# A change to a kernel

A Trainium2 kernel in Tile. Each change is traced through the code before it is run; then its result is given, and at the end why.

## The inputs

From the reference program:

~~~python
D_MODEL = 1024
BATCH = 1
SEQ = 2048
DEPTH = 1
CHUNK = 64
EPS = 1e-6
HEAD_DV = 64
MIX_W = D_MODEL
RET_W = MIX_W // 4
GLA_W = MIX_W // 4
HG_W = MIX_W - RET_W - GLA_W
RET_HEADS = RET_W // HEAD_DV
HG_HEADS = HG_W // HEAD_DV
GLA_HEADS = GLA_W // HEAD_DV
RET_DK = 64
HG_DK = 64
GLA_DK = HEAD_DV // 2
RET_KW = RET_HEADS * RET_DK
HG_FD = HG_HEADS * HG_DK
GLA_KW = GLA_HEADS * GLA_DK
GLA_RANK = 16
GLA_GATE_NORM = 16.0
ROPE_BASE = 10000.0
D_FF = 256 * ((8 * D_MODEL // 3 + 255) // 256)
CONV_W = 3
IN_SIZES = (RET_KW, RET_KW, RET_W, RET_W,
            HG_FD, HG_FD, HG_W, HG_W,
            GLA_KW, GLA_KW, GLA_W, GLA_W, GLA_RANK)
N_IN = sum(IN_SIZES)
kernel_name = "hybrid_ret_hgrn2_gla_convffn_adaln"
_drawn_inputs = setup_inputs
def setup_inputs(seed: int = 0) -> dict:
    key = jax.random.key(seed)
    ks = jax.random.split(key, 15)
    f32 = jnp.float32
    def nrm(k, shape, s):
        return jax.random.normal(k, shape, f32) * s
    return {
        "x": nrm(ks[0], (BATCH, SEQ, D_MODEL), 1.0),
        "c": nrm(ks[1], (BATCH, D_MODEL), 1.0),
        "w_in": nrm(ks[2], (DEPTH, D_MODEL, N_IN), D_MODEL ** -0.5),
        "w_gla_up": nrm(ks[3], (DEPTH, GLA_RANK, GLA_KW), GLA_RANK ** -0.5),
        "b_gla": nrm(ks[4], (DEPTH, GLA_KW), 0.01),
        "lb_logits": nrm(ks[5], (DEPTH, HG_FD), 0.5),
        "head_gain": 1.0 + nrm(ks[6], (DEPTH, MIX_W), 0.02),
        "w_out": nrm(ks[7], (DEPTH, MIX_W, D_MODEL), MIX_W ** -0.5),
        "w_ada": nrm(ks[8], (DEPTH, D_MODEL, 6 * D_MODEL), 0.5 * D_MODEL ** -0.5),
        "b_ada": nrm(ks[9], (DEPTH, 6 * D_MODEL), 0.01),
        "w_up": nrm(ks[10], (DEPTH, D_MODEL, 2 * D_FF), D_MODEL ** -0.5),
        "conv_w": nrm(ks[11], (DEPTH, CONV_W, 2 * D_FF), CONV_W ** -0.5),
        "conv_b": nrm(ks[12], (DEPTH, 2 * D_FF), 0.01),
        "w_down": nrm(ks[13], (DEPTH, D_FF, D_MODEL), D_FF ** -0.5),
        "final_gain": 1.0 + nrm(ks[14], (D_MODEL,), 0.02),
    }
def setup_inputs(seed=0):
    import zlib
    import numpy as np
    out = dict(_drawn_inputs(seed))
    spreads = {}
    factors = {'b_gla': 25.135,
     'head_gain': 71.122,
     'b_ada': 4.607,
     'conv_b': 106.994,
     'final_gain': 22.307}
    for name, (base, spread) in spreads.items():
        noise = np.random.default_rng([zlib.crc32(name.encode()), seed]).standard_normal(out[name].shape)
        drawn = base * np.exp(spread * noise) if base else spread * noise
        out[name] = __import__('jax').numpy.asarray(drawn.astype(out[name].dtype))
    for name, factor in factors.items():
        out[name] = (out[name] * factor).astype(out[name].dtype)
    return out
~~~

## The kernel

This version passes the check below. Parts that the changes do not touch are left out, as marked.

~~~python
import heapq
import math
from contextlib import ExitStack
import concourse.bass as bass
import concourse.tile as tile
from concourse import mybir
from concourse._compat import with_exitstack
F32 = mybir.dt.float32
F32R = mybir.dt.float32r
I32 = mybir.dt.int32
U32 = mybir.dt.uint32
AF = mybir.ActivationFunctionType
ALU = mybir.AluOpType
PSUM = bass.MemoryType.PSUM
P = 128
D = 1024
SEQ = 2048
KD = D // P
TB = 512
NB = SEQ // TB
NCH = TB // P
NCHUNK = SEQ // P
NS = NCH + 1
NTE, NTL = 6, 2
DFF = 2816
NF = DFF // P
EPS = 1e-6
FCH = [2] * 11
NSB = 2
SB = 2 * TB
ORDER = [("h", 0), ("g", 0), ("h", 1), ("h", 2), ("h", 3), ("r", 0), ("r", 1)]
KTILES = [t for kind, u in ORDER for t in {"h": [2 + u], "g": [6, 7], "r": [u]}[kind]]
V_BADA, V_BGLA, V_LB, V_HG, V_CW, V_CB, V_FG, NV = 0, 48, 49, 53, 61, 193, 237, 245
C_ID, C_CAUS, C_QD, C_KD, C_GC, C_ONE, C_SELH, C_SELG, NC_ = 0, 128, 256, 260, 264, 266, 267, 269, 273
MAGIC = float(0x5F3759DF)
NA4 = 8
NRAW = 2
HOT = 600
CHAIN = 400
M512, M256, MF, ML, MT, MO, MS = 0.227, 0.12, 0.224, 0.5, 0.44, 1.7, 0.85
LEVEL_GAP = (3.2, 4.2)
POST_GAP = 12.0
class Clock:
    def __init__(self):
        self.t, self.n, self.due, self.line, self.busy = 0.0, 0, [], [], False
    def at(self, us, fn):
        heapq.heappush(self.due, (self.t + us, self.n, fn))
        self.n += 1
    def _next(self):
        t, _, fn = heapq.heappop(self.due)
        self.t = max(self.t, t)
        fn()
    def adv(self, us):
        self.t += us
        while self.due and self.due[0][0] <= self.t:
            self._next()
    def until(self, done):
        while not done():
            self._next()
    def chain(self, gen, us):
        def step():
            for gap in gen:
                if gap is None:
                    self.busy = False
                    self._start()
                else:
                    self.at(gap, step)
                    return
        self.line.append((self.t + us, step))
        self._start()
    def _start(self):
        if not self.busy and self.line:
            self.busy = True
            t, step = self.line.pop(0)
            self.at(max(0.0, t - self.t), step)
@with_exitstack
def trunk(ctx, tc, xT, vecs, cvec, cst, rope, msk, wada, win, walow, wgla, wout, wup, wdown, out):
    nc = tc.nc
    pc = ctx.enter_context(tc.tile_pool(name="const", bufs=1))
    pdr = ctx.enter_context(tc.tile_pool(name="scratch", bufs=1, space=bass.MemoryType.DRAM))
    sb = lambda n, b: ctx.enter_context(tc.tile_pool(name=n, bufs=b))
    ph = sb("h", 1)
    pa = sb("a4", NA4)
    pw = sb("w", 3)
    pt = sb("tmp", 1)
    px = sb("x", 1)
    mix = ctx.enter_context(ExitStack())
    pu = mix.enter_context(tc.tile_pool(name="unit", bufs=2))
    p1 = mix.enter_context(tc.tile_pool(name="const1", bufs=1))
    pp = ctx.enter_context(tc.tile_pool(name="ps", bufs=1, space=PSUM))
    clock = Clock()
    adv = clock.adv
    def acc_ps(name):
        return pp.tile([P, 512], F32, tag="acc", name=name, bufs=4)
    def lev_ps(name):
        return pp.tile([P, 512], F32, tag="lev", name=name, bufs=2)
    def tiled(out, lhs, rhs, start=True, stop=True):
        for g in range(0, P, 32):
            T.matmul(out[g:g + 32], lhs[:, g:g + 32], rhs(g) if callable(rhs) else rhs, start=start, stop=stop)
    early_ps = acc_ps
    def late_ps(name):
        return pp.tile([P, 512], F32, tag="late", name=name, bufs=2)
    def tmp(name, shape=(P, 512)):
        return pt.tile(list(shape), F32, tag="te", name=name, bufs=NTE)
    def late(name):
        return pt.tile([P, 512], F32, tag="tl", name=name, bufs=NTL)
    def small(name, n=8):
        return pc.tile([P, n], F32, tag="sm", name=name, bufs=8)
    V, S, G, T = nc.vector, nc.scalar, nc.gpsimd, nc.tensor
    vec = pc.tile([P, 117], F32, tag="vec", name="vec")
    nc.sync.dma_start(vec[:], vecs[:, 0:117])
    c_all = pc.tile([P, NC_], F32, tag="cst", name="c_all")
    m_all = p1.tile([P, 5, 16], U32, tag="msk", name="m_all")
# ... lines 114 to 119 left out
    def newton(x, y, n):
        V.tensor_scalar(y[:].bitcast(I32), x[:].bitcast(I32), -0.5, MAGIC, op0=ALU.mult, op1=ALU.add)
        a = small("nw", n)
        for _ in range(3):
            V.scalar_tensor_tensor(a[:], y[:], -0.5, y[:], op0=ALU.mult, op1=ALU.mult)
            V.tensor_tensor(a[:], a[:], x[:], op=ALU.mult)
            V.scalar_tensor_tensor(y[:], a[:], 1.5, y[:], op0=ALU.add, op1=ALU.mult)
    oml = p1.tile([P, 4], F32, tag="oml", name="oml")
    lb = p1.tile([P, 4], F32, tag="lb", name="lb")
# ... lines 129 to 137 left out
    c_act = pa.tile([P, D], F32, tag="a4k", name="c_act")
    c_row = pt.tile([KD, P], F32, tag="te", name="c_row", bufs=NTE)
    nc.sync.dma_start(c_row[:], cvec.rearrange("o (k p) -> (o k) p", p=P))
    mod = pc.tile([P, 48], F32, tag="mod", name="mod")
# ... lines 142 to 144 left out
    def ada_load(m, early):
        if early:
            raw = pa.tile([P, D], F32, tag="a4k", name=f"wada{m}")
        else:
            raw = pw.tile([P, D], F32, tag="wraw", name=f"wada{m}", bufs=NRAW)
        nc.sync.dma_start(raw[:], wada[m])
        return raw
    def ada(m, raw=None):
        if raw is None:
            raw = ada_load(m, False)
        V.tensor_tensor_reduce(raw[:], raw[:], c_act[:], 1.0, bada1[:, m:m + 1], op0=ALU.mult, op1=ALU.add,
                               accum_out=mod[:, m:m + 1])
    SH1, SC1, G1, SH2, SC2, G2 = (mod[:, i * 8:i * 8 + 8] for i in range(6))
    kept = {}
    def keep(key, t):
        kept[key] = pdr.tile([P, 1024], F32, tag=f"kept{key}", name=f"kept{key}")
        nc.sync.dma_start(kept[key][:], t.bitcast(F32))
    later = []
    def ada_next():
        m = later.pop(0) if later else None
        if m is not None:
            ada(m)
    def piece(src, name, key, both=False, ahead=50, tags=(("whi", 3), ("wlo", 3))):
        ada_next()
        with tc.high_priority(offset=ahead):
            hi, lo = (pw.tile([P, 1024], F32R, tag=t, name=n + name, bufs=bufs) for n, (t, bufs) in zip("hl", tags))
# ... lines 171 to 174 left out
            raw = pw.tile([P, 1024], F32, tag="wraw", name="r" + name, bufs=NRAW)
# ... lines 176 to 185 left out
    def split3(ps, lhs, rhs, first, last, more=False):
        T.matmul(ps, lhs[0], rhs[0], start=first, stop=False, skip_group_check=more)
        T.matmul(ps, lhs[0], rhs[1], start=False, stop=False, skip_group_check=more)
        T.matmul(ps, lhs[1], rhs[0], start=False, stop=last, skip_group_check=more)
    h = [None] * KD
    HALVES = [slice(0, TB // 2), slice(TB // 2, TB)]
    ready = {}
    def cf_gemm(name, i, parts=(slice(0, TB),)):
        if name in ready:
            return ready.pop(name)
        hi, lo = piece(win[i], name, f"i{i}")
        ps = acc_ps("ps" + name)
        for ts in parts:
            for k in range(KD):
                sl = slice(k * P, (k + 1) * P)
                split3(ps[:, ts], (hi[:, sl], lo[:, sl]), (h[k][:, 0, ts], h[k][:, 1, ts]), k == 0, k == KD - 1)
                adv(3 * M512)
        return ps
    def tf_gemm(name, i):
        if name in ready:
            return ready.pop(name)
        pss = [acc_ps(f"ps{name}_{j}") for j in range(NCH // 2)]
        for half in range(2):
            hi, lo = piece(win[i + half], f"{name}_{half}", f"i{i + half}")
            for c in range(NCH):
                o = pss[c // 2][:, (c % 2) * 256:(c % 2) * 256 + 256]
                for kk in range(4):
                    k = half * 4 + kk
                    sl = slice(kk * 256, (kk + 1) * 256)
                    cs = slice(c * P, (c + 1) * P)
# ... lines 216 to 220 left out
    def tf512(name, i):
        pss = [acc_ps(f"ps{name}_{c}") for c in range(NCH)]
        for q4 in range(4):
            half, sub = q4 // 2, q4 % 2
            src = win[i + half:i + half + 3:2][:, :, sub * 512:(sub + 1) * 512].rearrange("a p n -> p a n")
            ada_next()
            with tc.high_priority(offset=50):
                raw = pw.tile([P, 2, 512], F32, tag="wraw", name=f"r{name}_{q4}", bufs=NRAW)
                nc.sync.dma_start(raw[:], src)
                hi = pw.tile([P, 2, 512], F32R, tag="whi", name=f"h{name}_{q4}")
                lo = pw.tile([P, 2, 512], F32R, tag="wlo", name=f"l{name}_{q4}")
# ... lines 232 to 239 left out
            for c in range(NCH):
                cs = slice(c * P, (c + 1) * P)
                for kk in range(2):
                    k = half * 4 + sub * 2 + kk
                    sl = slice(kk * 256, (kk + 1) * 256)
                    split3(pss[c][:].rearrange("p (a n) -> p a n", a=2), (h[k][:, 0, cs], h[k][:, 1, cs]),
                           (hi[:, :, sl], lo[:, :, sl]), k == 0, k == KD - 1)
                    adv(3 * M512)
        return pss
    def rstd(acc, name, bc, then, bank=None, gap=4.5):
        bank = bank or late_ps
        def first():
            p = bank("ss" + name)
            for c in range(NCH):
                tiled(p[:, c:c + 1], acc[:, c * P:(c + 1) * P], ones)
            x, r = small("ms" + name, NCH), small("rs" + name, NCH)
            with tc.high_priority(offset=CHAIN):
                V.tensor_scalar(x[:], p[:, 0:NCH], 1.0 / D, EPS, op0=ALU.mult, op1=ALU.add)
                newton(x, r, NCH)
            clock.at(gap, lambda: second(r))
        def second(r):
            p = bank("bc" + name)
            for c in range(NCH):
                T.matmul(p[:, c * P:(c + 1) * P], r[:, c:c + 1].to_broadcast([P, P]), ident, start=True, stop=True)
            S.copy(bc, p[:])
            then()
        return first
    def sumsq(acc, x, k, name, sl=slice(0, TB), first=None, room=None):
        if k == 0 if first is None else first:
            S.activation(acc[:, sl], x[:, sl], AF.Square)
        else:
            sq = (room or late)(f"sq{name}{k}")
            S.activation(sq[:, sl], x[:, sl], AF.Square)
            V.tensor_tensor(acc[:, sl], acc[:, sl], sq[:, sl], op=ALU.add)
    def new_acc(name):
        return px.tile([P, TB], F32, tag="ssacc", name="sa" + name, bufs=1)
    def scaled(t, bc, k):
        V.scalar_tensor_tensor(t, t, SC1[:, k:k + 1], bc, op0=ALU.mult, op1=ALU.mult)
    def high(t, k, name):
        h[k] = ph.tile([P, 2, TB], F32R, tag="h", name=f"ha{name}{k}", bufs=8)
        S.activation(h[k][:, 0, :], t, AF.Identity, bias=SH1[:, k:k + 1])
    def low(t, k):
        V.scalar_tensor_tensor(h[k][:, 1, :], t, SH1[:, k:k + 1], h[k][:, 0, :], op0=ALU.add, op1=ALU.subtract)
# ... lines 283 to 285 left out
    def x_tile(name, k):
        if k % 2 == 0:
            pair[0] = px.tile([P, SB], F32, tag="xy", name=name, bufs=4)
        return pair[0][:, (k % 2) * TB:(k % 2 + 1) * TB]
    pair = [None]
    def new_bc1(b):
        return px.tile([P, TB], F32, tag="bc1", name=f"bc1_{b}", bufs=1)
    def startup():
# ... lines 294 to 298 left out
        def weight(name, i):
            if name in "fq":
                raw = pw.tile([P, 1024], F32, tag="wraw", name="r" + name, bufs=NRAW)
            else:
                raw = p1.tile([P, 1024], F32, tag="qbd", name="r" + name, bufs=3)
            nc.sync.dma_start(raw[:], win[i])
            if name == "v1":
                t = [pa.tile([P, 1024], F32R, tag="a4k", name=n + name) for n in "hl"]
            else:
                t = [pw.tile([P, 1024], F32R, tag="w" + n, name=n[0] + name) for n in ("hi", "lo")]
            W[name] = [*t, raw, i]
        def cast(name):
            S.copy(W[name][0][:], W[name][2][:])
        def low_part(name):
            hi, lo, raw, i = W[name]
            V.tensor_tensor(lo[:], raw[:], hi[:], op=ALU.subtract)
        halves = {}
        def low_sum(name, j):
            hi, lo, raw, i = W[name]
            sl = slice(j * 512, (j + 1) * 512)
            ps = halves[name, j] = lev_ps(f"low{name}{j}")
            T.matmul(ps[:], ident, raw[:, sl], start=True, stop=False)
            T.matmul(ps[:], minus[:], hi[:, sl], start=False, stop=True)
        def low_out(name, j):
            S.copy(W[name][1][:, j * 512:(j + 1) * 512], halves.pop((name, j))[:])
        def cond(m):
            ada(m, raws.pop(m))
        def load(*ms):
            for m in ms:
                raws[m] = ada_load(m, True)
# ... lines 329 to 343 left out
        minus = pt.tile([P, P], F32R, tag="te", name="minus", bufs=NTE)
        acc = new_acc("n1_0")
# ... lines 346 to 384 left out
        def flush():
            for q in list(pending):
                if (q[0] if q[0] in "fq" else f"v{q[1] // 4}") in parts[q[2]]:
                    pending.remove(q)
                    put(*q)
# ... lines 390 to 422 left out
    def norm1_stat(b):
        acc = new_acc(f"n1_{b}")
        for k in range(KD):
            x = tmp(f"x{b}_{k}")
            nc.sync.dma_start(x[:], xT[b, :, k, :])
            sumsq(acc, x, k, f"n1_{b}_")
        bc1[b] = new_bc1(b)
        clock.at(22.0, rstd(acc, f"n1_{b}", bc1[b][:], lambda: done.add(("n1", b)), gap=14.0))
    def norm1_h(b):
        clock.until(lambda: ("n1", b) in done)
        for k in range(KD):
            t = tmp(f"xn{b}_{k}")
            nc.sync.dma_start(t[:], xT[b, :, k, :])
            scaled(t[:], bc1[b][:], k)
            high(t[:], k, f"{b}_")
            low(t[:], k)
    def new_qbd(name, n=64):
        q = p1.tile([P, 2, TB], F32, tag="qbd", name="qb" + name, bufs=3)
        for r0 in range(0, P, n):
            G.memset(q[r0:r0 + n, 1 - r0 // n % 2, :], 0.0)
        return q
    states = [p1.tile([P, NS, P], F32, tag=f"S{i}", name=f"S{i}") for i in range(7)]
    for st in states:
        G.memset(st[:], 0.0)
    def tok_tiles(name):
        return (pu.tile([P, NCH, P], F32, tag="v", name="v" + name, bufs=3),
                pu.tile([P, NCH, P], F32, tag="sg", name="sg" + name, bufs=3))
    def tok_evac(vsg, pss):
        v, sg = vsg
        for j, ps in enumerate(pss):
            p3 = ps[:].rearrange("p (c n) -> p c n", n=256)
            c2 = slice(2 * j, 2 * j + 2)
            S.copy(v[:, c2, :], p3[:, :, 0:P])
            S.activation(sg[:, c2, :], p3[:, :, P:256], AF.Sigmoid)
            V.tensor_tensor(sg[:, c2, :], sg[:, c2, :], p3[:, :, P:256], op=ALU.mult)
    def tok_evac4(vsg, pss, at):
        v, sg = vsg
        for c, ps in enumerate(pss):
            gate = ps[:, at + P:at + 256]
            S.copy(v[:, c, :], ps[:, at:at + P])
            S.activation(sg[:, c, :], gate, AF.Sigmoid)
            V.tensor_tensor(sg[:, c, :], sg[:, c, :], gate, op=ALU.mult)
    def post(o, sg, name):
        o8 = o[:].rearrange("p c (h e) -> p (c h) e", e=64)
        sq = late("osq" + name)
        S.activation(sq[:], o[:].rearrange("p c e -> p (c e)"), AF.Square)
        ms = small("oms" + name)
        V.tensor_reduce(ms[:], sq[:].rearrange("p (a e) -> p a e", e=64), axis=mybir.AxisListType.X, op=ALU.add)
        V.tensor_scalar(ms[:], ms[:], 1.0 / 64, EPS, op0=ALU.mult, op1=ALU.add)
        rs = small("ors" + name)
        newton(ms, rs, 8)
        V.tensor_tensor(o8, o8, rs[:].unsqueeze(2).to_broadcast([P, 8, 64]), op=ALU.mult)
        V.tensor_tensor(o[:], o[:], sg[:], op=ALU.mult)
    def transposed(b, pos, o, name):
        ps = late_ps("oT" + name)
        for c in range(NCH):
            T.transpose(ps[:, c * P:(c + 1) * P], o[:, c, :], ident)
        oT = pa.tile([P, 2, TB], F32R, tag="a4k", name="oT" + name)
        g = vec[:, V_HG + pos:V_HG + pos + 1]
        S.activation(oT[:, 0, :], ps[:], AF.Copy, scale=g)
        V.scalar_tensor_tensor(oT[:, 1, :], ps[:], g, oT[:, 0, :], op0=ALU.mult, op1=ALU.subtract)
        oTs[b][pos] = oT
    def attn_out(name, b, attn, v, qn, Sst):
        ps = late_ps("o" + name)
        for c in range(NCH):
            oc = ps[:, c * P:(c + 1) * P]
            inter = not (b == 0 and c == 0)
            if inter:
                tiled(oc, qn[:, c * P:(c + 1) * P], Sst[:, (b * NCH + c) % NS, :], stop=False)
            for hh in range(2):
                at, col = attn[hh]
                tiled(oc[:, hh * 64:hh * 64 + 64], at[:, (c * 2 + col) * P:(c * 2 + col + 1) * P],
                      v[:, c, hh * 64:hh * 64 + 64], start=not inter, stop=hh == 1 or not inter)
        return ps
    def carry(b, Sst, ps, decay):
        for c in range(NCH):
            for r0 in (0, 64):
                rs = slice(r0, r0 + 64)
                dst, u = Sst[rs, (b * NCH + c + 1) % NS, rs], ps[rs, c * 64:c * 64 + 64]
                if b == 0 and c == 0:
                    V.tensor_copy(dst, u)
                elif c < NCH - 1 or b < NB - 1:
                    V.scalar_tensor_tensor(dst, Sst[rs, (b * NCH + c) % NS, rs], decay(rs, c), u, op0=ALU.mult, op1=ALU.add)
    LEVELS = [1, 2, 4, 8, 16, 32, 64]
    EOFF = {2: 0, 4: 256, 8: 384, 16: 448, 32: 480, 64: 496, 128: 504}
    def decays(f, e):
        cur, tree = f[:], []
        for s in LEVELS:
            ev = cur.rearrange("p (n t) -> p n t", t=2)
            tree.append(ev)
            nn = TB // (2 * s)
            cur = e[:, EOFF[2 * s]:EOFF[2 * s] + nn]
            V.tensor_tensor(cur, ev[:, :, 0], ev[:, :, 1], op=ALU.mult)
        return tree, cur
    def gated(name, b, ui, pos, kq, q, decay, subs, qk, sel):
        Sst = states[ui]
        tree, cur = decay
        two = len(subs) > 1
        parts = [slice(0, 64), slice(64, P)] if two else [slice(0, P)]
        attns, nears = [], []
        for i, _ in enumerate(subs):
            at = pa.tile([P, 8 * P], F32, tag="a4k", name=f"at{name}_{i}")
            G.memset(at[:], 0.0)
            attns.append(at)
            near = pu.tile([P, 8, 32], F32, tag="rope" if i else "near", name=f"near{name}_{i}", bufs=1)
            G.memset(near[:], 0.0)
            nears.append(near)
        nh = 2 * len(subs)
        ps = late_ps("dt" + name)
        for c in range(NCH):
            tiled(ps[:, c * nh:(c + 1) * nh], qk[:, c * P:(c + 1) * P], sel)
        dots = pu.tile([P, NCH * nh], F32, tag="dots", name="dot" + name, bufs=3)
        S.copy(dots[:], ps[:, 0:NCH * nh])
        adv(ML)
        for li, s in enumerate(LEVELS):
# ... lines 538 to 571 left out
                                   near[r0:r0 + 32])
            adv(ML)
            yield LEVEL_GAP[two]
        ps = late_ps("kT" + name)
        for c in range(NCH):
            T.transpose(ps[:, c * P:(c + 1) * P], kq[:, c * P:(c + 1) * P], ident)
        kT = pu.tile([P, NCH, P], F32, tag="kT", name="kT" + name, bufs=1)
        with tc.high_priority(offset=CHAIN):
            S.copy(kT[:].rearrange("p c n -> p (c n)"), ps[:])
            if not two:
                r0, r1 = subs[0][0][1]
                S.copy(q[r0:r1, 0, :], q[r0:r1, 1, :])
        adv(MT)
        yield 1.8
        ps = late_ps("u" + name)
        for c in range(NCH):
            tiled(ps[:, c * 64:c * 64 + 64], kT[:, c, :],
                  lambda g: subs[g // 32 % len(subs)][1][:, c, g // 64 * 64:g // 64 * 64 + 64])
        with tc.high_priority(offset=CHAIN):
            carry(b, Sst, ps, lambda rs, c: cur[rs, c:c + 1])
        adv(ML)
        yield 2.2
        os = []
        for i, (rows, v, sg) in enumerate(subs):
            if i:
                yield 2.2
            o = pu.tile([P, NCH, P], F32, tag="o", name=f"o{name}_{i}")
            dd = dots[:].rearrange("p (c h) -> p c h", h=nh)[:, :, 2 * i:2 * i + 2]
# ... lines 600 to 608 left out
                                op=ALU.add)
                post(o, sg, f"{name}_{i}")
            os.append(o)
        yield None
        for i, o in enumerate(os):
            yield POST_GAP if i == 0 else 3.0
            transposed(b, pos + i, o, f"{name}_{i}")
            adv(MT)
    def unit_h(b, u, pos):
        nm = f"h{b}_{u}"
        kq = pu.tile([P, TB], F32, tag="k", name="k" + nm, bufs=3)
        f = pu.tile([P, TB], F32, tag="f", name="f" + nm, bufs=3)
        e = pu.tile([P, TB], F32, tag="e", name="e" + nm)
        ps = cf_gemm("hf" + nm, 4 * u + 1)
        sf, sn = tmp("sf" + nm), tmp("sn" + nm)
        S.activation(sf[:], ps[:], AF.Sigmoid)
        S.activation(sn[:], ps[:], AF.Sigmoid, scale=-1.0)
        V.tensor_scalar(f[:], sf[:], oml[:, u:u + 1], lb[:, u:u + 1], op0=ALU.mult, op1=ALU.add)
        V.tensor_scalar(kq[:], sn[:], oml[:, u:u + 1], None, op0=ALU.mult)
        ps = cf_gemm("hq" + nm, 4 * u)
        sq = tmp("sq" + nm)
        S.activation(sq[:], ps[:], AF.Sigmoid)
        V.tensor_tensor(sq[:], ps[:], sq[:], op=ALU.mult)
        qk = tmp("qk" + nm)
        V.tensor_tensor(qk[:], sq[:], kq[:], op=ALU.mult)
        rows = [(0, 64), (64, 128)]
        q = new_qbd(nm)
        V.tensor_tensor(sq[:], sq[:], f[:], op=ALU.mult)
        for hh, (r0, r1) in enumerate(rows):
            S.copy(q[r0:r1, hh, :], sq[r0:r1, :])
        decay = decays(f, e)
        subs = [(rows, *tok_tiles(nm))]
        clock.chain(gated(nm, b, u, pos, kq, q, decay, subs, qk, selh), 9.0 if b == u == 0 else 6.0)
        tok_evac(subs[0][1:], tf_gemm("vg" + nm, 4 * u + 2))
    alow = p1.tile([P, KD, 32], F32R, tag="alow", name="alow")
    gup = p1.tile([32, P], F32, tag="gup", name="gup")
    def gla_weights():
        raw = pt.tile([P, KD, 16], F32, tag="te", name="alraw", bufs=NTE)
        nc.sync.dma_start(raw[:], walow)
        last = [S.copy(alow[:, :, 0:16], raw[:]).ins,
                V.tensor_tensor(alow[:, :, 16:32], raw[:], alow[:, :, 0:16], op=ALU.subtract).ins]
        nc.sync.dma_start(gup[0:16, :], wgla)
        nc.sync.dma_start(gup[16:32, :], wgla)
        return last
    def unit_g(b, pos):
        nm = f"g{b}"
        kq = pu.tile([P, TB], F32, tag="k", name="k" + nm, bufs=3)
        f = pu.tile([P, TB], F32, tag="f", name="f" + nm, bufs=3)
        e = pu.tile([P, TB], F32, tag="e", name="e" + nm)
# ... lines 658 to 682 left out
        decay = decays(f, e)
        subs = []
        q = new_qbd(nm, 32)
        for i in range(2):
            rows = [(32 * i, 32 * i + 32), (64 + 32 * i, 96 + 32 * i)]
            for r0, r1 in rows:
                S.copy(q[r0:r1, i, :], qs[r0:r1, :])
            subs.append((rows, *tok_tiles(f"{nm}_{i}")))
        clock.chain(gated(nm, b, 4, pos, kq, q, decay, subs, qk, selg), 14.0)
        pss = tf512(f"vg{nm}", 18)
        for i in range(2):
            tok_evac4(subs[i][1:], pss, 256 * i)
    rots = {}
    def unit_r(b, r, pos):
        nm = f"r{b}_{r}"
        if r == 0:
            rots[b] = pu.tile([P, NCH, 2, 32], F32, tag="rope", name="rope" + nm, bufs=1)
            nc.sync.dma_start(rots[b][:], rope[b])
        cos, sin = (rots[b][:, :, i, :] for i in range(2))
        kk = pu.tile([P, NCH, P], F32, tag="kk", name="kk" + nm)
        kc = pu.tile([P, TB], F32, tag="k", name="kc" + nm, bufs=3)
        q = p1.tile([P, 2, TB], F32, tag="qbd", name="q" + nm, bufs=3)
# ... lines 705 to 722 left out
        V.tensor_tensor(kk[:].rearrange("p c (h n) -> p c h n", n=64),
                        a[1][:].rearrange("p (c h n) -> p c h n", c=NCH, n=64),
                        kd.unsqueeze(1).unsqueeze(3).to_broadcast([P, NCH, 2, 64]), op=ALU.mult)
        clock.chain(retention(nm, b, r, pos, a[0], kk, kc, q, vsg), 11.0)
    def retention(nm, b, r, pos, a, kk, kc, q, vsg):
        v, sg = vsg
# ... lines 729 to 735 left out
        qn = pu.tile([P, TB], F32, tag="f", name="qn" + nm, bufs=3)
# ... lines 737 to 741 left out
        for c in range(NCH):
            tiled(ps[:, c * 64:c * 64 + 64], kk[:, c, :], lambda g: v[:, c, g // 64 * 64:g // 64 * 64 + 64])
        with tc.high_priority(offset=CHAIN):
            carry(b, Sst, ps, lambda rs, c: gc[rs, :])
        adv(2 * MT + ML)
        yield 3.5
        at = pa.tile([P, 8 * P], F32, tag="a4k", name="at" + nm)
        pss = [lev_ps(f"sc{nm}_{hh}") for hh in range(2)]
        for c in range(NCH):
            for g in range(0, P, 32):
# ... lines 752 to 759 left out
        adv(MS)
        yield 3.0
        ps = attn_out(nm, b, [(at, hh) for hh in range(2)], v, qn, Sst)
        o = pu.tile([P, NCH, P], F32, tag="o", name="o" + nm)
# ... lines 764 to 766 left out
                            ps[:].rearrange("p (c h e) -> p c h e", h=2, e=64),
                            qd.unsqueeze(1).unsqueeze(3).to_broadcast([P, NCH, 2, 64]), op=ALU.mult)
            post(o, sg, nm)
        adv(MO)
        yield None
        yield POST_GAP
        transposed(b, pos, o, nm)
        adv(MT)
    x1 = [None] * KD
    x1d = {(b, m): pdr.tile([P, TB], F32, tag=f"x1d{b}_{m}", name=f"x1d{b}_{m}") for b in range(NB) for m in range(KD)}
    h2d = {(b, m): pdr.tile([P, TB], F32, tag=f"h2d{b}_{m}", name=f"h2d{b}_{m}") for b in range(NB) for m in range(KD)}
    gs = {(s, i, k): pdr.tile([P, TB], F32, tag=f"gs{s}_{i}_{k}", name=f"gs{s}_{i}_{k}")
          for s in range(NSB) for i in range(1, 8) for k in range(NF // 2)}
    sums = {}
    def new_sums(key):
        n = f"sums{key[0]}{key[1]}"
        sums[key] = pdr.tile([P, 4, 512], F32, tag=n, name=n)
        return sums[key]
    def weight_sums(kind, n):
        src = wdown if kind == "d" else wup
        t1, t2, t3 = (px.tile([P, SB], F32, tag="xy", name=f"ws{kind}{n}_{i}", bufs=4) for i in range(3))
# ... lines 788 to 797 left out
        nc.sync.dma_start(d[:, 2:4, :].rearrange("p a n -> p (a n)"), t1[:])
    def out_piece(b, half, i):
        return piece(wout[half * 4 + i], f"wo{b}_{half}_{i}", f"o{half * 4 + i}",
                     both=True, ahead=250 if (b, half) == (0, 0) else 600 if (b, half) == (NB - 1, 1) else 50,
                     tags=[("wraw", NRAW)] * 2 if (b, half, i) == (NB - 1, 1, 3) else (("whi", 3), ("wlo", 3)))
    def out_part(b, half, wp, ps, m, ks):
        ops = oTs[b][4 * half:4 * half + 4]
        for k in ks:
            ws = slice(k * 256 + (m % 2) * P, k * 256 + (m % 2) * P + P)
            split3(ps[:], (wp[0][:, ws], wp[1][:, ws]), (ops[k][:, 0, :], ops[k][:, 1, :]), k == 0, k == 3, True)
            adv(3 * M512)
    def out_begin(b, half, i):
        wp = out_piece(b, half, i)
        pss = [acc_ps(f"y{b}_{half}_{m}") for m in (2 * i, 2 * i + 1)]
        for m, ps in zip((2 * i, 2 * i + 1), pss):
            out_part(b, half, wp, ps, m, range(3))
        return wp, pss
    def out_half(b, half, acc=None, after_pieces=None, begun=(), room=None):
        for i in range(4):
            wp, pss = begun[i] if i < len(begun) else (out_piece(b, half, i), None)
            if i == 3 and after_pieces:
                after_pieces()
            for m in (2 * i, 2 * i + 1):
                if half == 0:
                    x1[m] = x_tile(f"x1_{b}_{m}", m)
                    nc.sync.dma_start(x1[m], xT[b, :, m, :])
                ps = pss[m % 2] if pss else acc_ps(f"y{b}_{half}_{m}")
                out_part(b, half, wp, ps, m, range(3, 4) if pss else range(4))
                with tc.high_priority(offset=HOT):
                    V.scalar_tensor_tensor(x1[m], ps[:], G1[:, m:m + 1], x1[m], op0=ALU.mult, op1=ALU.add)
                if half == 1:
                    with tc.high_priority(offset=HOT):
                        sumsq(acc, x1[m], m, f"n2_{b}_", room=room)
    put_off = []
    def out_finish(b, after_pieces=None, begun=(), room=None):
        acc = new_acc(f"n2_{b}")
        out_half(b, 1, acc, after_pieces, begun, room)
        rows = list(x1)
        bc = px.tile([P, TB], F32, tag="bc2", name=f"bc2_{b}", bufs=1)
        def then():
            with tc.high_priority(offset=HOT if b < NB - 1 else -100):
                for m in range(KD):
                    nc.sync.dma_start(x1d[b, m][:], rows[m])
                    t = rows[m] if b == NB - 1 else tmp(f"t2_{b}_{m}")[:]
                    V.scalar_tensor_tensor(t, rows[m], SC2[:, m:m + 1], bc[:], op0=ALU.mult, op1=ALU.mult)
                    S.activation(t, t, AF.Identity, bias=SH2[:, m:m + 1])
                    nc.sync.dma_start(h2d[b, m][:], t)
            done.add(("n2", b))
        clock.at(4.0, rstd(acc, f"n2_{b}", bc[:], then if b else lambda: put_off.append(then), gap=8.0 if b < NB - 1 else 10.0))
    nth = {"w4": 0}
    def take(ring, places):
        nth[ring] += 1
        return places[(nth[ring] - 1) % len(places)]
    def hc_tile(name):
        pool, tag, bufs, whole = hc_room.pop(0)
        if whole:
            t = (pool or pg).tile([P, 2, 512], F32R, tag=tag, name=name, bufs=bufs)
            return t[:, 0, :], t[:, 1, :]
        hi, lo = (pool.tile([P, 512], F32R, tag=tag, name=n + name, bufs=bufs) for n in "hl")
        return hi[:], lo[:]
    def w4_tile(name):
        tag, bufs = take("w4", W4)
        return pw.tile([P, 1024], F32R, tag=tag, name=name, bufs=bufs)
    R_H, R_HC, R_A4 = [(ph, "h", 8, True)] * 8, [(None, "hc", 8, True)] * 8, [(pa, "a4k", NA4, True)] * NA4
    R_T = [(pt, "te", NTE, False)] * 3 + [(pt, "tl", NTL, False)]
    hc_room = R_H + R_HC + R_T + R_A4
    W4 = [("wraw", NRAW)] * 2 + [("whi", 3), ("wlo", 3)] * 3
    def split(src, hi, lo):
        S.copy(hi, src)
        V.tensor_tensor(lo, src, hi, op=ALU.subtract)
        return hi, lo
    def low_inputs(s, tile):
        B = {}
        for i in (1, 2):
            for k in range(4):
                x = tile(f"hr{s}_{i}_{k}a")
                nc.sync.dma_start(x[:], h2d[2 * s, k + 4 * (i - 1)][:])
                B[i, k] = split(x[:], *hc_tile(f"B{s}_{i}_{k}"))
        return B
    def up_op(A, s, f, i, src):
        t = w4_tile(f"A{s}_{f}_{i}")
        A[i] = split(src, t[:, 0:512], t[:, 512:1024])
    def product(ps, A, B, i, first):
        for k in range(4):
            sl = slice(k * P, (k + 1) * P)
            split3(ps[:], (A[i][0][:, sl], A[i][1][:, sl]), B[i, k],
                   first and k == 0, k == 3, not first)
            adv(3 * M512)
    made = {}
    def early_sums(k):
        t1, t2 = (px.tile([P, SB], F32, tag="xy", name=f"es{k}_{i}", bufs=4) for i in range(2))
# ... lines 889 to 891 left out
        def op(i, src):
            made[i, k] = pdr.tile([P, TB], F32, tag=f"made{i}_{k}", name=f"made{i}_{k}")
            nc.sync.dma_start(made[i, k][:], src)
        t3 = px.tile([P, SB], F32, tag="xy", name=f"es{k}_2", bufs=4)
# ... lines 896 to 904 left out
    def load_made(i, tile):
        r = []
        for k in range(4):
            x = tile(f"hm{i}_{k}")
            G.dma_start(x[:], made[i, k][:])
            r.append(x)
        return r
    def split_made(B, i, raw):
        for k, x in enumerate(raw):
            B[i, k] = split(x[:], *hc_tile(f"B0_{i}_{k}"))
    oTs = [[None] * KD for _ in range(NB)]
    mk = {"h": unit_h, "g": lambda b, u, pos: unit_g(b, pos), "r": unit_r}
    PE, DVE, ACT, SP = (getattr(mybir.EngineType, n) for n in ("PE", "DVE", "Activation", "SP"))
    ctx.enter_context(tc.manual_schedule(engines={PE}))
# ... lines 919 to 930 left out
    for b in range(NB):
# ... lines 932 to 936 left out
        for i, (kind, u) in enumerate(ORDER):
            if i == len(ORDER) - 3 and b + 1 < NB:
                norm1_stat(b + 1)
            mk[kind](b, u, pos)
# ... lines 941 to 945 left out
            if b == 1 and i == 3:
                assert not later
                clock.until(lambda: put_off)
                put_off.pop()()
            if i == 0 and b:
                clock.until(lambda: None not in oTs[b - 1])
                out_finish(b - 1)
            if b == NB - 1 and 1 <= i <= 4:
                early_sums(i - 1)
            if b and i >= (4 if b == 1 else 1):
                for _ in range(2 if b == 2 or (b, i) == (1, 6) else 1):
                    weight_sums(*jobs.pop(0))
        if b + 1 < NB:
            norm1_h(b + 1)
        else:
            B = low_inputs(0, tmp)
        clock.until(lambda: None not in oTs[b][:4])
        out_half(b, 0)
    with tc.high_priority(offset=300):
        A = {}
        for i in range(2):
            r = tmp(f"r0{i}_0_0")
            nc.sync.dma_start(r[:], wup[0][:, 512 * i:512 * i + 512])
            up_op(A, 0, 0, i + 1, r[:])
    begun = late_ps("X0_0"), lev_ps("Y0_0")
    for i, ps in zip((1, 2), begun):
        product(ps, A, B, i, True)
    with tc.high_priority(offset=100):
        out_begun = [out_begin(NB - 1, 1, 0)]
        raw6, raw5 = (load_made(i, tmp) for i in (6, 5))
    clock.until(lambda: None not in oTs[NB - 1])
    with tc.high_priority(offset=100):
        out_begun.append(out_begin(NB - 1, 1, 1))
    mix.close()
    pg = ctx.enter_context(tc.tile_pool(name="gemm", bufs=1, reuse_waits="tile"))
    def t2k(name):
        return pg.tile([P, 512], F32, tag="t2k", name=name, bufs=4)
    def t2s(name):
        return pg.tile([P, 512], F32, tag="t2s", name=name, bufs=2)
    def t2m(name):
        return pg.tile([P, 512], F32, tag="t2m", name=name, bufs=3)
    def raw_half(src, name):
        t = pg.tile([P, 512], F32, tag="graw", name=name, bufs=4)
        nc.sync.dma_start(t[:], src)
        return t[:]
    def up_op_in(B, i, k, src):
        B[i, k] = split(src[:], *hc_tile(f"B1_{i}_{k}"))
    def up_inputs(B):
        def raw(t, k, why):
            x = t2m(f"hr1_{t}_{k}{why}")
            nc.sync.dma_start(x[:], h2d[2 + t, k][:])
            return x
        op = lambda i, k, src: up_op_in(B, i, k, src)
        for i in (1, 2):
            for k in range(4):
                op(i, k, raw(0, k + 4 * (i - 1), "a"))
                yield
        for k in range(4):
            b11, b12, b22 = raw(0, k, "b"), raw(1, k, "b"), raw(1, k + 4, "b")
            V.tensor_tensor(b11[:], b12[:], b11[:], op=ALU.subtract)
            op(5, k, b11)
            yield
            V.tensor_tensor(b11[:], b22[:], b11[:], op=ALU.subtract)
            op(6, k, b11)
            nc.sync.dma_start(t2d[k][:], b11[:])
            yield
            V.tensor_tensor(b12[:], b22[:], b12[:], op=ALU.subtract)
            op(7, k, b12)
            yield
    def up_inputs_rest(B):
        for k in range(4):
            t2, b21 = t2k(f"hr1_t2_{k}"), t2k(f"hr1_b21_{k}")
            nc.sync.dma_start(t2[:], t2d[k][:])
            nc.sync.dma_start(b21[:], h2d[2, k + 4][:])
            V.tensor_tensor(b21[:], b21[:], t2[:], op=ALU.subtract)
            up_op_in(B, 4, k, b21)
        for k in range(4):
            b22 = t2k(f"hr1_b22_{k}")
            nc.sync.dma_start(b22[:], h2d[3, k + 4][:])
            up_op_in(B, 3, k, b22)
    t2d = [pdr.tile([P, TB], F32, tag=f"t2d{k}", name=f"t2d{k}") for k in range(4)]
    def up_weights(s, f, A=None):
        nm = f"{s}_{f}"
        op = lambda i, src: up_op(A, s, f, i, src)
        half = lambda n, j: raw_half(wup[2 * f + n][:, 512 * j:512 * j + 512], f"r{n}{j}_{nm}")
        begun, A = A, A or {}
        if not begun:
            rv = half(0, 0), half(0, 1)
            op(1, rv[0])
            op(2, rv[1])
        s1, s2, s3, s4 = (t2s(f"s{i}_{nm}") for i in range(4))
        if ("u", f) in sums:
            for i, (t, j) in zip((6, 5, 7, 4, 3), ((s2, 1), (s1, 0), (s3, 2), (None, 1), (s4, 3))):
                if t is None:
                    op(4, half(1, 1))
                else:
                    nc.sync.dma_start(t[:], sums["u", f][:, j, :])
                    op(i, t[:])
            return A
        rg = half(1, 0), half(1, 1)
        d = new_sums(("u", f))
        V.tensor_tensor(s1[:], rg[0], rg[1], op=ALU.add)
# ... lines 1048 to 1058 left out
    def conv(s, u, t, y):
        cw = vec2[:, 3 * t:3 * t + 3]
        S.activation(y[:], u[:, 2:SB + 2], AF.Identity, bias=vec2[:, V_CB - V_CW + t:V_CB - V_CW + t + 1], scale=cw[:, 2:3])
        V.scalar_tensor_tensor(y[:], u[:, 1:SB + 1], cw[:, 1:2], y[:], op0=ALU.mult, op1=ALU.add)
        V.scalar_tensor_tensor(y[:], u[:, 0:SB], cw[:, 0:1], y[:], op0=ALU.mult, op1=ALU.add)
        if s < NSB - 1:
            G.tensor_copy(halo[:, t, :], u[:, SB:SB + 2])
    even = [None]
    def up_second(st):
# ... lines 1068 to 1075 left out
        yv = px.tile([P, SB], F32, tag="xy", name="yv" + nm, bufs=4)
        conv(s, uv, f, yv)
        yg = px.tile([P, SB], F32, tag="xy", name="yg" + nm, bufs=4)
# ... lines 1079 to 1095 left out
    def up_first(s, f, A, B, before, begun=None):
        nm = f"{s}_{f}"
        X, Y = begun or ((late_ps if s and not f else acc_ps)("X" + nm), lev_ps("Y" + nm))
        Z = acc_ps("Z" + nm)
        uv, ug = (pg.tile([P, SB + 16], F32, tag="u", name=n + nm, bufs=3) for n in ("uv", "ug"))
# ... lines 1101 to 1112 left out
        def second():
            if not begun:
                product(Y, A, B, 2, True)
            with tc.high_priority(offset=HOT):
                V.tensor_tensor(uv[:, 2:514], Y[:], m1[:], op=ALU.add)
# ... lines 1118 to 1130 left out
    def up_stage(s, A, B, begun=None):
        before = None
        for f in range(NF):
            if f:
                with tc.high_priority(offset=150):
                    A = up_weights(s, f)
            before = up_first(s, f, A, B, before, None if f else begun)
        up_second(before)
    BLOCK = {1: (0, 0), 2: (0, 1), 4: (1, 1), 5: 0, 6: 1, 7: 2, 3: 3}
    INTO = {1: [(0, 0)], 2: [(0, 0)], 6: [(1, 0)], 5: [(1, 0), (1, 4)], 7: [(1, 4)], 4: [(0, 4)], 3: [(1, 0)]}
    WHOLE = {2, 4, 5, 3}
    TURN = (1, 2, 6, 7, 4, 5, 3)
    def down_rows(s):
        y = {}
        for m in range(0, 6, 2):
            t = pg.tile([P, SB + 16], F32, tag="u", name=f"y{s}_0_{m}", bufs=3)
# ... lines 1147 to 1155 left out
        return y
    def down_norm(s, h, y, acc, bc, bank=None):
        b = 2 * s + h
        order = [6, 7, 0, 1, 2, 3, 4, 5] if h == 0 else range(KD)
        def scale(m):
            V.scalar_tensor_tensor(y[h, m], y[h, m], vec2[:, V_FG - V_CW + m:V_FG - V_CW + m + 1], bc[:], op0=ALU.mult, op1=ALU.mult)
            G.dma_start(out[b, :, m, :], y[h, m])
            if m == order[-1]:
                done.add(("n3", b))
        def then():
            for i, m in enumerate(order):
                clock.at(2.0 * i, lambda m=m: scale(m))
        clock.at(7.0 if h else 10.0, rstd(acc, f"n3_{b}", bc[:], then, bank=bank, gap=8.0))
    def last_operands(s):
        r = []
        for k in range(NF // 2):
            nm = f"{s}_3_{k}"
            with tc.high_priority(offset=60):
                ra = raw_half(sums["d", k][:, BLOCK[3], :], "rd" + nm)
                at = pa.tile([P, 1024], F32R, tag="a4k", name="dA" + nm) if k < 8 else w4_tile("dA" + nm)
                A = split(ra, at[:, 0:512], at[:, 512:1024])
                rb = t2k("rb" + nm)
                nc.sync.dma_start(rb[:], gs[s, 3, k][:])
                bt = ph.tile([P, 2, 512], F32R, tag="h", name="dB" + nm, bufs=8) if k < 8 else \
                    pg.tile([P, 2, 512], F32R, tag="hc", name="dB" + nm, bufs=8)
                r.append((A, split(rb[:], bt[:, 0, :], bt[:, 1, :])))
        return r
    def last_product(s, y, acc):
        ops = last_operands(s)
        n = TB // 2
        def run(banks, ps, cols, cost):
            for k, (A, B) in enumerate(ops):
                for p, bank in zip(ps, banks):
                    sl = slice(p * P, (p + 1) * P)
                    split3(bank, [a[:, sl] for a in A], [x[:, cols] for x in B], k == 0, k == len(ops) - 1)
                    adv(3 * cost)
        def add(bank, p, cols, last=False):
            with tc.high_priority(offset=HOT):
                V.scalar_tensor_tensor(y[1, p][:, cols], bank, G2[:, p:p + 1], y[1, p][:, cols], op0=ALU.mult,
                                       op1=ALU.add)
                if not last:
                    sumsq(acc, y[1, p], p, f"n3_{s}_1_", sl=cols, first=False)
                    return
                sq = late(f"sqn3_{s}_1_{p}")
                S.activation(sq[:, cols], y[1, p][:, cols], AF.Square)
                return sq
        def sums_of(p, t, src, first):
            for c in range(2):
                T.matmul(p[:, c:c + 1], src[:, t * n + c * P:t * n + (c + 1) * P], ones, start=first and c == 0,
                         stop=not first and c == 1, skip_group_check=True)
        def norm(t, p, sq, banks):
            cols = slice(t * n, (t + 1) * n)
            def first():
                sums_of(p, t, sq, False)
                x, r = small(f"msn3_{t}", 2), small(f"rsn3_{t}", 2)
                with tc.high_priority(offset=HOT):
                    V.tensor_scalar(x[:], p[:, 0:2], 1.0 / D, EPS, op0=ALU.mult, op1=ALU.add)
                    newton(x, r, 2)
                clock.at(4.0, lambda: second(r))
            def scale(m, bc):
                V.scalar_tensor_tensor(y[1, m][:, cols], y[1, m][:, cols], vec2[:, V_FG - V_CW + m:V_FG - V_CW + m + 1], bc[:, 0:n],
                                       op0=ALU.mult, op1=ALU.mult)
                if m % 2:
                    src = y["pair", m // 2][:].rearrange("p (a n) -> p a n", a=2)
                    nc.sync.dma_start(out[2 * s + 1, :, m - 1:m + 1, cols], src[:, :, cols])
                if t == 1 and m == KD - 1:
                    done.add(("n3", 2 * s + 1))
            def second(r):
                bc = banks(f"bcn3_{s}_1_{t}")
                for c in range(2):
                    T.matmul(bc[:, c * P:(c + 1) * P], r[:, c:c + 1].to_broadcast([P, P]), ident, start=True, stop=True)
                for m in range(KD):
                    clock.at(0.6 * m, lambda m=m: scale(m, bc))
# ... lines 1229 to 1243 left out
    def down_stage(s, between):
        X = [acc_ps(f"dX{s}_{p}") for p in range(4)]
        y = None
        accs = [px.tile([P, TB], F32, tag=t, name=f"n3a{s}_{h}", bufs=1) for h, t in enumerate(("ssacc", "bc2"))]
        for i in TURN:
# ... lines 1249 to 1256 left out
            for k in range(NF // 2):
                nm = f"{s}_{i}_{k}"
                with tc.high_priority(offset=60):
# ... lines 1260 to 1267 left out
                    bt = pg.tile([P, 2, 512], F32R, tag="hc", name="dB" + nm, bufs=8)
                    B = split(rb[:], bt[:, 0, :], bt[:, 1, :])
# ... lines 1270 to 1286 left out
            if i == 4:
                bc = px.tile([P, TB], F32, tag="bc1", name=f"n3b{s}_0", bufs=1)
                down_norm(s, 0, y, accs[0], bc, acc_ps)
        bc = px.tile([P, TB], F32, tag="ssacc", name=f"n3b{s}_1", bufs=1)
# ... lines 1291 to 1294 left out
    halo = pg.tile([P, 2 * NF + 4, 2], F32, tag="halo", name="halo")
    vec2 = pg.tile([P, NV - V_CW], F32, tag="vec2", name="vec2")
# ... lines 1297 to 1309 left out
    B = {}
    ahead = up_inputs(B)
    down_stage(0, ahead)
    A = up_weights(1, 0)
    for _ in ahead:
# ... lines 1315 to 1327 left out
    rope = np.stack([tab(np.cos(ang)), tab(np.sin(ang))], 3)
# ... lines 1329 to 1355 left out
    def tf(x, y):
        m = np.concatenate([x, y], 1).reshape(2, 4, P, 256).transpose(0, 2, 1, 3)
        return [m[0].reshape(P, 1024), m[1].reshape(P, 1024)]
# ... lines 1359 to 1384 left out
    cst, rope, msk = _constants(np)
# ... lines 1386 to 1393 left out
def _build(arrays):
    import concourse.bacc as bacc
    nc = bacc.Bacc("TRN2", target_bir_lowering=False, num_devices=1)
    aps = [nc.dram_tensor(n, a.shape, mybir.dt.from_np(a.dtype), kind="ExternalInput").ap()
           for n, a in arrays.items()]
    out = nc.dram_tensor("out", (NB, P, KD, TB), F32, kind="ExternalOutput").ap()
    with tile.TileContext(nc) as tc:
        trunk(tc, *aps, out)
    return nc
def kernel(**inputs):
    import numpy as np
    from concourse.bass_utils import run_bass_kernel_spmd
    arrays = _pack(np, {k: np.asarray(v) for k, v in inputs.items()})
    nc = _build(arrays)
    r = run_bass_kernel_spmd(nc, [arrays], core_ids=[0])
    o = r.results[0]["out"]
    return np.ascontiguousarray(o.transpose(0, 3, 2, 1)).reshape(1, SEQ, D)
~~~

## The check

Each version is built for the chip and then run in the instruction-level simulator with its race detector on. The run must end, and the outputs must be finite and agree with the reference within bounds. A version can fail by a data race, a semaphore race, a deadlock, NaN or inf, wrong values, a read of memory that it has not written, or a refusal by the build. The simulator fills memory that was never written with NaN and refuses most reads of bytes that still belong to an earlier tile. Tile gives a tile its slot at its first write; tiles of one tag take their slots in the order in which the code first writes them, while other ready work may be reordered; a deadlock over slots is found when the kernel is built.

## Change 1, to the kernel above

~~~diff
--- before.py
+++ after.py
@@ -38,8 +38,8 @@
 HOT = 600
 CHAIN = 400
 M512, M256, MF, ML, MT, MO, MS = 0.227, 0.12, 0.224, 0.5, 0.44, 1.7, 0.85
-LEVEL_GAP = (3.2, 4.2)
-POST_GAP = 12.0
+LEVEL_GAP = (3.6, 4.6)
+POST_GAP = 14.0
 class Clock:
     def __init__(self):
         self.t, self.n, self.due, self.line, self.busy = 0.0, 0, [], [], False
@@ -572,6 +572,7 @@
                                    near[r0:r0 + 32])
             adv(ML)
             yield LEVEL_GAP[two]
+        yield None
         ps = late_ps("kT" + name)
         for c in range(NCH):
             T.transpose(ps[:, c * P:(c + 1) * P], kq[:, c * P:(c + 1) * P], ident)
@@ -609,7 +610,6 @@
                                 op=ALU.add)
                 post(o, sg, f"{name}_{i}")
             os.append(o)
-        yield None
         for i, o in enumerate(os):
             yield POST_GAP if i == 0 else 3.0
             transposed(b, pos + i, o, f"{name}_{i}")
@@ -970,6 +970,7 @@
     begun = late_ps("X0_0"), lev_ps("Y0_0")
     for i, ps in zip((1, 2), begun):
         product(ps, A, B, i, True)
+    clock.until(lambda: None not in oTs[NB - 1][4:7])
     with tc.high_priority(offset=100):
         out_begun = [out_begin(NB - 1, 1, 0)]
         raw6, raw5 = (load_made(i, tmp) for i in (6, 5))
~~~

### Trace

1. Hunks in order.
 - `LEVEL_GAP` 3.2/4.2 becomes 3.6/4.6 and `POST_GAP` 12.0 becomes 14.0. These are emission-clock numbers: no shape or index changes, only where chain steps fall among the PE instructions.
 - `gated`: a `yield None` is added after the level loop. Tags whose users now interleave include "late", "lev", "a4k", "kT", "near"/"rope", "dots", "o", "sm".
 - `gated`: the `yield None` after the `post` loop is removed.
 - Driver: `clock.until(lambda: None not in oTs[NB - 1][4:7])` is added before `out_begin(NB - 1, 1, 0)`.

2. What does `None` do? In `step`, `if gap is None: self.busy = False; self._start()` does not return, so the same generator runs on to its `kT` step and returns at `yield 1.8`. `_start` only pushes the next chain on the heap. Each chain still yields `None` exactly once, so `busy` is released once per chain. `retention` keeps its own `None` after `post`. No chain is lost.

3. Does "kT" (bufs=1) break? Chain A writes kT and reads it in the `u` step 0.44 + 1.8 later. A following gated chain B first passes seven levels, each 0.5 + 3.6, about 28.7, before its own kT. A's read comes first in code.

4. Is "near" (bufs=1) still read by A when B does `G.memset(near[:], 0.0)`? The last visible use, `near[r0:r0 + 32])`, stands before `adv(ML)` in the level loop, hence before the new `None`. Lines 538–571 and 600–608 are partly unseen; nothing printed after the loop names it. The "rope" sibling is used only by unit g, and `rots` is made five units later. Any overlap would be ordered by Tile's slot release.

5. Is the recurrent state safe? `carry` and `attn_out` use `states[ui]`, one per unit. Unit h0's next chain is a whole block away, so overlapping neighbours touch different `Sst`. `cur`, `q`, `dots` and `subs` are generator locals.

6. "late" has two PSUM slots. In kT, u, oT and the visible attention step, the evacuation is emitted in the same step as the matmuls, before a yield. `adv` sits after the evacuation, so nested events do not cut between them. Two interleaved tails cannot hold both banks while awaiting an evacuation later in code. "lev" is used inside the partly unseen level lines; step A leaves that loop before B enters it.

7. "o" has two slots. Unit g holds o0 until the first transpose and o1 until the second, about 0.44+1.8+0.5+2.2+1.7+2.2+1.7+14+0.44+3 = 28.0 after its `None`. Unit h1's o comes no sooner than 28.7+0.44+1.8+0.5+2.2 = 33.6. Closed by more than five units of time.
 For h3, r0, r1: h3's transpose is at about 20.6. r0 reaches its o after at least 1.38+3.5+0.85+3.0 = 8.7, and r1 could do so at 19.1 if already queued. A third o would then come before h3's transpose in code. Is that a deadlock? The o write is on VectorE; PE goes on to h3's `transposed` with the second "late" slot, which releases h3's o. Also r1 is registered only at the end of `unit_r` and then waits 11.0. No cycle is visible.

8. "a4k" has eight slots. At g/h1 the overlap is oT0, two `at` of g and one of h1, plus c_act in block 0. The tight place is `out_half(0, 0)`: oT0–3 are live to its end, with c_act, oT4, oT5 and r1's `at` making eight. oT6 would make nine if emitted before r1's `attn_out` frees `at` and before the last pieces. r0's post lies within about 3 of r1's start at the earliest, and oT6 comes 1.7 + 14 = 15.7 after it; r1's `attn_out` is about 9 after r1's start. With r1 started promptly, `at` is free first. If r1 starts much later, the count depends on how far the clock moves in `unit_r` and `retention`. This is not settled.

9. Ring lag: a single h chain held the line for about 32.5; now 28.7. Unit g falls from about 43 to 36. The first chain's carry is about 2.8 later, but later chains start earlier, so "e" (2) and "v"/"sg"/"f"/"k"/"qbd" (3) are mostly freed earlier relative to the units.

10. The added `until`: `out_begin` reads `ops[k]` for `range(3)`, positions 4, 5, 6. With POST_GAP 14, oT6 could be `None` there; the new line forces it. Events for r0 are on the heap or in `line`, so `_next` has entries. Position 7 is read only after the existing full `until`. X0_0 and Y0_0 hold one "late" and one "lev" bank during it. r1's scores take two "lev" tiles, and Y0_0 is read later by `up_first`.

11. Weighing: data dependencies stay tracked by Tile, values are unchanged, and the riskiest access is the "a4k" count around `out_half(0, 0)` with oT6. `POST_GAP` at 14 keeps oT6 behind r1's `attn_out`. The forecast is a pass, with a slot deadlock as the main alternative.

Verdict before the run: it passes the check (chance of passing: 68 in 100).

### Result

The version deadlocked.

~~~text
DeadlockException: Deadlock detected!
Tile nearg2_0_8953 (needed by I-8954, InstMemset from kernel.py::528) is waiting for a slot of tag 'near' of pool 'unit' (bufs=1); all of that tag's slots are held by nearh2_0_0_8195.
Tile wsd2_0_9120 (needed by I-9123, InstDMACopy from kernel.py::788) is waiting for a slot of tag 'xy' of pool 'x' (bufs=4); all of that tag's slots are held by x1_1_0_7716, x1_1_2_7759, x1_1_4_7841, x1_1_6_7913.
Tile roper2_0_10681 (needed by I-10682, InstDMACopy from kernel.py::700) is waiting for a slot of tag 'rope' of pool 'unit' (bufs=1); all of that tag's slots are held by nearg2_1_8957.
Tile atr1_1_7862 (needed by I-7897, InstTensorTensor from kernel.py::757) is waiting for a slot of tag 'a4k' of pool 'a4' (bufs=8); all of that tag's slots are held by c_act_99, oTg1_0_6155, oTg1_1_6277, oTh1_0_0_4992, oTh1_1_0_6702, oTh1_2_0_7213, oTh1_3_0_7742, oTr1_0_7776.
Tile qbh2_2_9902 (needed by I-9903, InstMemset from kernel.py::442) is waiting for a slot of tag 'qbd' of pool 'const1' (bufs=3); all of that tag's slots are held by qbg2_8848, qbh2_0_8104, qbh2_1_9342.
Tile lvgh2_0_0_8125 (needed by I-8129, InstDMACopy from kernel.py::179) is waiting for a slot of tag 'wlo' of pool 'w' (bufs=3); all of that tag's slots are held by lhfh2_0_8021, lhqh2_0_8061, lwo1_0_3_7910.
Tile hvgh2_0_0_8124 (needed by I-8128, InstTensorCopy from kernel.py::177) is waiting for a slot of tag 'whi' of pool 'w' (bufs=3); all of that tag's slots are held by hhfh2_0_8020, hhqh2_0_8060, hwo1_0_3_7909.
Tile wada44_8305 (needed by I-8306, InstDMACopy from kernel.py::150) is waiting for a slot of tag 'wraw' of pool 'w' (bufs=2); all of that tag's slots are held by rvgh2_0_0_8126, rvgh2_0_1_8183.
If the tiles on a line above must be live at the same time, raise bufs= for their tag or give some of them another tag.
  line 1408, in kernel: nc = _build(arrays)
  line 1401, in _build: with tile.TileContext(nc) as tc:
~~~

## Trying a fix

Step 8 foresaw this. `a4k` has eight slots, filled by c_act_99 and seven `oT` tiles including oTr1_0_7776; atr1_1_7862 is the ninth, in block 1. The repair must keep r0's `transposed` behind r1's `attn_out`, whatever the clock gaps.

~~~diff
--- before.py
+++ after.py
@@ -768,7 +768,10 @@
                             qd.unsqueeze(1).unsqueeze(3).to_broadcast([P, NCH, 2, 64]), op=ALU.mult)
             post(o, sg, nm)
+        done.add(("att", b, pos))
         adv(MO)
         yield None
         yield POST_GAP
+        while ("att", b, KD - 1) not in done:
+            yield 0.5
         transposed(b, pos, o, nm)
         adv(MT)
~~~

r0 now writes its `oT` only after r1's scores tile has had its last read in code, so `c_act`, six `oT` tiles and that tile make eight. r1's `oT` follows 15.7 later on the clock, which should fall past `out_half(1, 0)`. The poll ends because r1 starts once r0 has yielded `None`. New risks are r0's `o` tile held longer in a ring of two, and a later slot fault hidden until now, so a pass is likelier but not certain. Chance of passing: 70 in 100.

The patched version passed the check.

The pass confirms that holding r0's transpose until r1's `attn_out` removes the deadlock; the patched version was not run on a chip. It cures the fault and keeps the whole change. Where r1 lags, r0's transpose can no longer go ahead, in any block. "Whatever the clock gaps" covers position 6: position 7 still stays behind `out_half` only by clock distance. If it came sooner, its tile would wait for reads of `out_half` that stand ahead of its own reader, the second half, so a full ring there would not by itself close this cycle.

## Why change 1 failed

PE keeps the order of the code (`manual_schedule(engines={PE})`), so no tile may need a slot of a full ring when the reads that would free one stand behind the tile's own reader. Here `attn_out` reads `at` ahead of `out_half`'s last matmuls. Before the change, the later `None` in `gated` kept the line busy through h3's attention and post, which likely started r0 late enough.

On a chip. The build stops while the instructions are being ordered, so no program exists and nothing reaches a chip.

The trace in hindsight. Step 8 had the count and left the order "not settled", while step 11 closed it with "`POST_GAP` at 14 keeps oT6 behind r1's `attn_out`". That assumed that r1 starts promptly after r0's post. Step 7 had already noted that r1 registers only at the end of `unit_r` and then waits 11.0, so the gap from r0's `None` need not cover it.

`clock.chain(..., 11.0)` and `max(0.0, t - self.t)` show that freeing the line earlier can advance r0 but cannot start r1 before its own due time.

Step 8 also looked only at `out_half(0, 0)`, with "c_act in block 0". The message shows c_act still live in block 1, although `assert not later` holds at `b == 1 and i == 3`; what fills `later` afterwards is not printed.

Step 9 took earlier chains mostly as a relief; for `a4k` they were the harm. The patched version keeps step 10's `until`, so that line was not the fault. Step 4 also miscounts: `rots` is made in r0, four units after g in `ORDER`, not five; this did not decide the result.

To carry over. When a change lets chains start earlier on a clock that fixes PE order, recount each shared ring in every block with long-lived tiles included, and check every possible start of the next chain, not just the prompt one: either the count holds, or the reads that free a slot stand ahead of the waiting tile's own reader.
